# A change to a kernel

A Trainium2 kernel in raw Bass. Each change is traced through the code before it is run; then its result is given, and at the end why.

## The inputs

From the reference program:

~~~python
D_MODEL = 1024
BATCH = 1
SEQ = 256
DEPTH = 2
DEC_BATCH = 8
DEC_SEQ = 16
PAST_LEN = 512
CHUNK = 64
QBLK = 128
N_MIXERS = 2
N_MLA = (DEPTH + 1) // 2
N_RET = DEPTH // 2
MLA_HEADS = D_MODEL // 128
QK_NOPE = 128
QK_ROPE = 64
V_HEAD = 128
Q_LORA = 3 * D_MODEL // 8
KV_LORA = D_MODEL // 4
MLA_SCALE = (QK_NOPE + QK_ROPE) ** -0.5
RET_HEADS = 4
RET_DK = D_MODEL // RET_HEADS
RET_DV = 2 * D_MODEL // RET_HEADS
FFN_DIM = 256 * ((8 * D_MODEL // 3 + 255) // 256)
EPS = 1e-6
ROPE_THETA = 10000.0
kernel_name = 'mla_retention_macaron_stream_step'
_drawn_inputs = setup_inputs
def setup_inputs(seed: int = 0) -> dict:
    key = jax.random.key(seed)
    ks = iter(jax.random.split(key, 40))
    D, F = D_MODEL, FFN_DIM
    def nrm(shape, scale=1.0):
        return jax.random.normal(next(ks), shape, jnp.float32) * scale
    def gain(shape):
        return 1.0 + 0.01 * jax.random.normal(next(ks), shape, jnp.float32)
    return {
        'x_prompt': nrm((BATCH, SEQ, D)),
        'x_sample': nrm((DEC_BATCH, DEC_SEQ, D)),
        'cache_ckv': nrm((N_MLA, DEC_BATCH, PAST_LEN, KV_LORA)),
        'cache_kpe': nrm((N_MLA, DEC_BATCH, PAST_LEN, QK_ROPE)),
        'state_ret': nrm((N_RET, DEC_BATCH, RET_HEADS, RET_DK, RET_DV)),
        'norm_ffn1': gain((DEPTH, D)),
        'w_ffn1_gate': nrm((DEPTH, D, F), D ** -0.5),
        'w_ffn1_up': nrm((DEPTH, D, F), D ** -0.5),
        'w_ffn1_down': nrm((DEPTH, F, D), F ** -0.5),
        'norm_mix': gain((DEPTH, D)),
        'w_dq': nrm((N_MLA, D, Q_LORA), D ** -0.5),
        'q_norm': gain((N_MLA, Q_LORA)),
        'w_uq': nrm((N_MLA, Q_LORA, MLA_HEADS * (QK_NOPE + QK_ROPE)), Q_LORA ** -0.5),
        'w_dkv': nrm((N_MLA, D, KV_LORA + QK_ROPE), D ** -0.5),
        'kv_norm': gain((N_MLA, KV_LORA)),
        'w_uk': nrm((N_MLA, KV_LORA, MLA_HEADS, QK_NOPE), KV_LORA ** -0.5),
        'w_uv': nrm((N_MLA, KV_LORA, MLA_HEADS, V_HEAD), KV_LORA ** -0.5),
        'w_o_mla': nrm((N_MLA, MLA_HEADS * V_HEAD, D), (MLA_HEADS * V_HEAD) ** -0.5),
        'w_ret_in': nrm((N_RET, D, 2 * RET_HEADS * RET_DK + 2 * RET_HEADS * RET_DV), D ** -0.5),
        'ret_gn': gain((N_RET, RET_HEADS * RET_DV)),
        'w_ret_out': nrm((N_RET, RET_HEADS * RET_DV, D), (RET_HEADS * RET_DV) ** -0.5),
        'norm_ffn2': gain((DEPTH, D)),
        'w_ffn2_gate': nrm((DEPTH, D, F), D ** -0.5),
        'w_ffn2_up': nrm((DEPTH, D, F), D ** -0.5),
        'w_ffn2_down': nrm((DEPTH, F, D), F ** -0.5),
        'norm_final': gain((D,)),
    }
def setup_inputs(seed=0):
    import zlib
    import numpy as np
    out = dict(_drawn_inputs(seed))
    spreads = {}
    factors = {'norm_ffn1': 6.905,
     'norm_mix': 3.635,
     'q_norm': 8.0,
     'kv_norm': 5.83,
     'ret_gn': 64.0,
     'norm_ffn2': 21.911,
     'norm_final': 31.365}
    for name, (base, spread) in spreads.items():
        noise = np.random.default_rng([zlib.crc32(name.encode()), seed]).standard_normal(out[name].shape)
        drawn = base * np.exp(spread * noise) if base else spread * noise
        out[name] = jnp.asarray(drawn.astype(out[name].dtype))
    for name, factor in factors.items():
        out[name] = (out[name] * factor).astype(out[name].dtype)
    return out
~~~

## The kernel

This version passes the check below. Parts that the changes do not touch are left out, as marked.

~~~python
from contextlib import ExitStack
import concourse.bass as bass
import numpy as np
from concourse import mybir
from concourse.alu_op_type import AluOpType as ALU
F32 = mybir.dt.float32
F32R = mybir.dt.float32r
ACT = mybir.ActivationFunctionType
AX = mybir.AxisListType
P = 128
D_MODEL, SEQ, DEPTH, DEC_BATCH, DEC_SEQ, PAST_LEN = 1024, 256, 2, 8, 16, 512
CHUNK, QBLK = 64, 128
MLA_HEADS, NOPE, ROPE, Q_LORA, KV_LORA = D_MODEL // 128, 128, 64, 3 * D_MODEL // 8, D_MODEL // 4
# ... lines 14 to 17 left out
EPS = 1e-6
ROPE_THETA = 10000.0
T = SEQ + DEC_BATCH * DEC_SEQ
# ... lines 21 to 23 left out
KQ = Q_LORA // P
KV = KV_LORA // P
SLOT = 2 * KD * P
# ... lines 27 to 34 left out
NG = RET_GAIN + RET_HEADS * RET_DV // P + 3
N_NORMS = 3 * DEPTH + 1
STORES = 2 + TT + 1
HN = D_MODEL // 2
def stream_kernel(nc, a, out):
    ctx = ExitStack()
    with ctx:
        def sb(name, shape, dt=F32, where=ctx):
            return where.enter_context(nc.sbuf_tensor(name, shape, dt))
        def tile(t, i, n=T):
            flat = t[:, :, :].rearrange("p k n -> p (k n)")
            return flat[:, i * n:(i + 1) * n] if isinstance(i, int) else flat[:, bass.ds(i * n, n)]
# ... lines 47 to 49 left out
        def sem(name):
            if name not in sems:
                sems[name] = ctx.enter_context(nc.semaphore(name))
            return sems[name]
# ... lines 54 to 60 left out
        X = gains_x[:, NG:].rearrange("p (k n) -> p k n", k=KD)
        ident = sb("ident", [P, P])
        ones_r = sb("ones", [P, P], F32R)
        ones = ones_r[:, :].bitcast(F32)
# ... lines 65 to 68 left out
        root_y = sb("root_y", [P, 4])
# ... lines 70 to 115 left out
        def part_hi(act, c, s, turn, j):
# ... lines 117 to 119 left out
            half = slice(j * KD * P, (j + 1) * KD * P)
            act.activation(WH[:, s, half], RAW[:, s, half], ACT.Copy).then_inc(hi_done if j else sem("half_hi"), 1)
        def part_lo(dve, c, s, nth, j):
# ... lines 123 to 126 left out
            half = slice(j * KD * P, (j + 1) * KD * P)
# ... lines 128 to 135 left out
        def norm_tile_act(act, s, m, g, base=0, xh=XH):
            act.wait_ge(sem(f"x_ready{s}"), m + (base + 1))
            act.activation(tile(xh, m), tile(X, m), ACT.Copy, scale=g).then_inc(sem("xh"), 1)
        def norm_tile_dve(dve, s, m, g, xh=XH, xl=XL):
            dve.wait_ge(sem("xh"), m + (KD * s + 1))
            dve.scalar_tensor_tensor(tile(xl, m), tile(X, m), g, tile(xh, m).bitcast(F32),
                                     ALU.mult, ALU.subtract).then_inc(sem("xl"), 1)
        def norm_sums_pool(pool, s, base=0, tiles=KD):
            pool.wait_ge(sem(f"x_ready{s}"), base + 1)
            pool.tensor_tensor(acc[:, :], X[:, 0, :], X[:, 0, :], ALU.mult).then_inc(sem("acc"), 1)
            with pool.Fori(1, tiles) as m:
                pool.wait_ge(sem(f"x_ready{s}"), m + (base + 1))
                pool.wait_ge(sem("acc"), m + KD * s)
                pool.tensor_tensor(sq[:, 0, :], tile(X, m), tile(X, m), ALU.mult).then_inc(sem("sq"), 1)
                pool.wait_ge(sem("sq"), m + (KD - 1) * s)
                pool.tensor_tensor(acc[:, :], acc[:, :], sq[:, 0, :], ALU.add).then_inc(sem("acc"), 1)
        def square_act(act, s, m):
            if m >= 3:
                act.wait_ge(sem("acc"), KD * s + m - 1)
            act.activation(sq[:, m % 2, :] if m else acc[:, :], X[:, m, :], ACT.Square).then_inc(sem("sq" if m else "acc"), 1)
        def norm_adds_pool(pool, s):
            for m in range(1, KD):
                pool.wait_ge(sem("sq"), (KD - 1) * s + m)
                pool.wait_ge(sem("acc"), KD * s + m)
                pool.tensor_tensor(acc[:, :], acc[:, :], sq[:, m % 2, :], ALU.add).then_inc(sem("acc"), 1)
        def sum_hi_act(act, s):
            act.wait_ge(sem("acc"), KD * (s + 1))
            act.activation(acch[:, :], acc[:, :], ACT.Copy).then_inc(sem("acc_hi"), 1)
        def sum_lo_dve(dve, s):
            dve.wait_ge(sem("acc_hi"), s + 1)
            dve.tensor_tensor(accl[:, :], acc[:, :], acch[:, :].bitcast(F32), ALU.subtract).then_inc(sem("acc_lo"), 1)
        def sum_bank(s):
            return norm_ps if s else gate_ps[1]
        def norm_sum_pe(pe, s):
            pe.wait_ge(sem("acc_lo"), s + 1)
            ps = sum_bank(s)
# ... lines 172 to 178 stand in the diff
        def norm_root_dve(dve, s):
            dve.wait_ge(sem("root_done"), s + 1)
            dve.reciprocal(rsb[:, 0:T], var[:, :]).then_inc(sem("rs"), 1)
# ... lines 182 to 192 left out
        def start_sp(sp):
            for k in range(KD):
# ... lines 195 to 199 left out
                        sp.dma_start(piece(RAW, k)[:, c * 2 * P:(c + 1) * 2 * P], a["w_first"][:, k, c * 2 * P:(c + 1) * 2 * P])\
                          .then_inc(raw_in[s], 16)
                else:
# ... lines 203 to 209 stand in the diff
            act.wait_ge(*((raw_in[k // KS], 32) if is_last(k) else (sem(f"x_in{k}"), 32) if k else (sem("piece_in"), 16)))
            act.activation(piece(WH, k), piece(RAW, k), ACT.Copy).then_inc(hi_done if is_last(k) else sem("piece_hi"), 1)
        def piece_lo(dve, k):
            dve.wait_ge(*((hi_done, k // KS + 1) if is_last(k) else (sem("piece_hi"), pieces_before(k) + 1)))
            dve.tensor_tensor(piece(WL, k), piece(RAW, k), piece(WH, k).bitcast(F32), ALU.subtract)\
               .then_inc(lo_done if is_last(k) else sem("piece_lo"), 1)
        def start_act(act):
            for k in range(ON_ACT):
                load_frames(act, k)
            def square(k):
                act.activation(Y[:, k, :] if k else acc[:, :], X[:, k, :], ACT.Square).then_inc(sem("sq" if k else "acc"), 1)
            for k in range(KD):
# ... lines 222 to 228 left out
                act.activation(XH[:, k, :], X[:, k, :], ACT.Copy, scale=gain(k)).then_inc(sem("xh"), 1)
# ... lines 230 to 232 left out
            for k in range(KS, KD):
                square(k)
            sum_hi_act(act, 0)
# ... lines 236 to 243 stand in the diff
                dve.wait_ge(sem("acc"), k)
                dve.tensor_tensor(acc[:, :], acc[:, :], Y[:, k, :], ALU.add).then_inc(sem("acc"), 1)
            dve.wait_ge(sem("x_in0"), 16)
            dve.tensor_scalar(XH[:, 0, :], X[:, 0, :], gain(0), None, ALU.mult).then_inc(sem("xh"), 1)
# ... lines 248 to 250 left out
            for k in range(1, KS):
                add(k)
# ... lines 253 to 259 left out
        class Ffn:
# ... lines 261 to 281 left out
            def load_gate(self, sp, i, j):
                cols = bass.ds((2 * i + j) * P, P)
                load(sp, self.c0 + j + 2 * i, (self.c0 + j) % 2, [((0, KD * P), self.wg[:, :, cols]),
                                                                  ((KD * P, 2 * KD * P), self.wu[:, :, cols])])
            def sp(self, sp):
# ... lines 287 to 297 left out
                with sp.Fori(0, KD) as m:
                    for j in (0, 1):
                        c = self.c1 + j + 2 * m
                        k0, k1 = j * HALF, j * HALF + HALF // 2
                        cols = bass.ds(m * P, P)
# ... lines 303 to 392 left out
            def pe_down_rows(self, pe):
# ... lines 394 to 426 left out
                for half in (0, 1):
                    products(N_DOWN - 2, TT - 1, half, False)
                    products(N_DOWN - 1, TT - 1, half, True).then_inc(sem("y_acc"), 1)
            def act(self, act):
                def gate_pair(i, widths):
                    for j in (0, 1):
# ... lines 433 to 441 left out
                        act.activation(tile(AH, n), au[:, j, :], ACT.Copy, scale=self.a_scale).then_inc(self.ah_done, 1)
                if self.first:
# ... lines 444 to 447 left out
                    for j in (0, 1):
                        act.wait_ge(self.act_done, j + 1)
                        act.activation(AH[:, j, :], au[:, j, :], ACT.Copy).then_inc(self.ah_done, 1)
# ... lines 451 to 456 left out
                def split(m, j, width):
                    if width:
                        split_hi(act, self.c1 + 2 + j + 2 * m, (self.c1 + j) % 2, (self.c1 + j) // 2 + 1 + m, width)
# ... lines 460 to 466 stand in the diff
                    return
                with act.Fori(0, KD - 1) as m:
                    split(m, 0, HALF * P)
                    split(m, 1, HALF * P)
                    normalise(m)
                split(KD - 1, 0, self.next_widths[0])
                normalise(KD - 1)
                sum_hi_act(act, self.s + 1)
                split(KD - 1, 1, self.next_widths[1])
                if not self.root_later:
                    norm_root_act(act, self.s + 1)
            def dve(self, dve):
                def gate_pair(i, widths):
                    for j in (0, 1):
# ... lines 481 to 497 left out
                        if self.last:
                            dve.scalar_tensor_tensor(tile(AL, n), au[:, j, :], self.a_scale, tile(AH, n).bitcast(F32),
                                                     ALU.mult, ALU.subtract).then_inc(self.al_done, 1)
                        else:
                            dve.tensor_tensor(tile(AL, n), au[:, j, :], tile(AH, n).bitcast(F32), ALU.subtract).then_inc(self.al_done, 1)
# ... lines 503 to 561 left out
        def end_act(act):
            for t in range(TT):
                for half in (0, 1):
                    act.wait_ge(sem("y_acc"), t + 1 if t < TT - 1 else TT + half)
                    act.activation(y_squares[half], y_acc[t][half][:, :], ACT.Square, accum_out=ys[:, half, t:t + 1]).then_inc(sem("y_sq"), 1)
# ... lines 567 to 572 left out
            act.activation(y_rows[:, TT - 1, 0:HN], y_rows[:, TT - 1, 0:HN], ACT.Copy, scale=ys[:, 3, TT - 1:TT]).then_inc(sem("y_scaled"), 1)
            act.wait_ge(sem("y_scaled"), 1)
            act.dma_start(out["y"][(TT - 1) * P:T, 0:HN], y_rows[:, TT - 1, 0:HN]).then_inc(sem("stored"), 16)
        def end_dve(dve):
            gain_rows = last_ffn.gain_rows()
            dve.wait_ge(sem("g_rows_in"), 16)
            for t in range(TT):
                dve.wait_ge(sem("y_sq"), 2 * t + 1)
                dve.tensor_scalar(ys[:, 2, t:t + 1], ys[:, 0, t:t + 1], 1.0 / D_MODEL, EPS, ALU.mult, ALU.add).then_inc(sem("y_bias"), 1)
# ... lines 582 to 584 left out
                dve.reciprocal(ys[:, 3, t:t + 1], ys[:, 3, t:t + 1]).then_inc(sem("y_inverse"), 1)
                dve.wait_ge(sem("y_inverse"), t + 1)
                for half in (0, 1) if t < TT - 1 else (1,):
                    cols = slice(half * HN, (half + 1) * HN)
# ... lines 589 to 598 left out
        NC = PAST_LEN // P
        HQ = MLA_HEADS * DEC_SEQ
        PAST, NEW = slice(0, PAST_LEN), slice(PAST_LEN, PAST_LEN + P)
# ... lines 602 to 629 stand in the diff
                pe_sin = sb("pe_sin", [P, T], F32, r1)
                pe_swap = sb("pe_swap", [P, T], F32, r1)
                rq = sb("rq", [P, T], F32, r1)
# ... lines 633 to 635 left out
                ckv = sb("ckv", [P, KV, T], F32, r1)
# ... lines 637 to 651 left out
        class Mla:
# ... lines 653 to 663 left out
            def sp(self, sp):
# ... lines 665 to 681 left out
                for g in range(KD // 2):
                    load(sp, c + 7 + g, (c + 7 + g) % 2, [(first, wo[:, :, 2 * g * P:(2 * g + 1) * P]),
                                                          (second, wo[:, :, (2 * g + 1) * P:(2 * g + 2) * P])])
                    if g == 1:
                        sp.dma_start(wukT[:, :, :], a["w_ukT"]).then_inc(sem("wukT_in"), 16)
                        for b in range(2):
# ... lines 688 to 695 stand in the diff
                sp.wait_ge(sem("m_rope"), 3 + 3 * 4)
                sp.dma_start(out["new_ckv"], ckvT).then_inc(sem("stored"), 16)
                sp.dma_start(out["new_kpe"], kpT[0:ROPE, :]).then_inc(sem("stored"), 16)
                for b in range(NCB - 1):
                    sp.dma_start(cc[:, b, :, :], a["ckv"][b]).then_inc(sem(f"cc_in{b}"), 16)
                for b in range(2, DEC_BATCH + 1):
                    if b < DEC_BATCH:
                        sp.wait_ge(*((sem("m_sscores"), 2 * (b - N_KT + 1)) if b >= N_KT else (sem("m_keys"), MLA_HEADS)))
                        self.load_keys(sp, b)
                    if b == 3:
                        sp.wait_ge(sem("m_prTurned"), MLA_HEADS)
# ... lines 707 to 710 left out
            def pe(self, pe):
# ... lines 712 to 736 left out
                for g in range(4):
                    q, s = 3 + g, (c0 + 3 + g) % 2
                    pe.wait_ge(lo_done, c0 + q + 1)
                    for part in range(3):
                        ps = (gate_ps, up_ps, down_ps)[part][q % 2]
                        def w(Wt, k):
                            lo = (2 * k + part if part < 2 else 2 * KQ + k) * P
# ... lines 744 to 782 left out
            def pe_prompt(self, pe):
                pe.wait_ge(sem("ident_in"), 16)
                pe.wait_ge(sem("wuv_in"), 16)
                def values(i):
                    kt_, half = i // 2, i % 2
# ... lines 788 to 799 left out
                def keys(h):
# ... lines 801 to 825 left out
                    mm.then_inc(sem("m_scores"), 1)
# ... lines 827 to 849 left out
                def sample_queries(i):
                    ps = gate_ps[i % 2]
                    if i == 0:
                        pe.wait_ge(sem("m_kn"), MLA_HEADS)
                        pe.wait_ge(sem("wukT_in"), 16)
                    if i >= 2:
                        pe.wait_ge(sem("m_lat"), KV * (i - 1))
# ... lines 857 to 881 left out
                mix(MLA_HEADS - 2)
                turn(MLA_HEADS - 1)
                self.sample_scores(pe, 0)
                mix(MLA_HEADS - 1)
                self.sample_scores(pe, 1)
                new_rows()
            VAL_BANKS = (norm_ps, misc_ps, down_ps[1], down_ps[0])
# ... lines 889 to 896 stand in the diff
                if b == 1:
                    pe.wait_ge(sem("m_ol"), MLA_HEADS - 1)
                if b < 2:
                    pe.wait_ge(sem("m_exp"), 2 * (MLA_HEADS - 1 + b))
                else:
# ... lines 902 to 917 stand in the diff
                    for k in range(NC):
                        mm = pe.transpose(gate_ps[0][:, k * P:(k + 1) * P], ps_[:, b % 2, k * P:(k + 1) * P], ident[:, :])
                    mm.then_inc(sem("m_psTurned"), 1)
                def mix(b):
# ... lines 922 to 926 left out
                    if b == 1:
                        pe.wait_ge(sem("m_ol"), MLA_HEADS)
# ... lines 929 to 951 left out
                pe.wait_ge(sem("m_olat"), DEC_BATCH)
                value_out(0, 0)
                value_out(4, 0)
                pe.wait_ge(sem("m_olat"), DEC_BATCH + 1)
# ... lines 956 to 960 left out
            def act(self, act):
                def swap(n):
# ... lines 963 to 965 left out
                    for lo in range(0 if n else ROPE, P, ROPE):
                        mid, hi = lo + ROPE // 2, lo + ROPE
# ... lines 968 to 980 left out
                act.activation(acch[:, :], acc_kv[:, :], ACT.Copy).then_inc(sem("m_sum_hi"), 1)
                swap(0)
                for q in range(3, 6):
# ... lines 984 to 986 left out
                    if q == 3:
                        act.wait_ge(sem("m_sskv"), 1)
                        act.wait_ge(sem("m_rq"), 1)
                        act.activation(var[:, 0:T], norm_ps[:, 0:T], ACT.Sqrt, bias=root_y[:, 3:4], scale=1.0 / KV_LORA).then_inc(sem("m_var_kv"), 1)
# ... lines 991 to 997 left out
                def new_rows():
                    act.wait_ge(sem("m_tok_turned"), 1)
                    act.activation(tok[:, :], down_ps[1][:, 0:KV_LORA], ACT.Copy).then_inc(sem("m_tok"), 1)
                def sample_queries(i):
                    act.wait_ge(sem("m_qlat"), i + 1)
                    ps = gate_ps[i % 2]
                    for t in range(KV):
                        act.activation(lat[:, t, :, 2 * i:2 * i + 2, :].rearrange("p b e q -> p e b q"),
                                       ps[:, t * 2 * P:(t + 1) * 2 * P].rearrange("p (e b q) -> p e b q", e=2, b=DEC_BATCH),
                                       ACT.Copy).then_inc(sem("m_lat"), 1)
                def keys(h):
                    act.wait_ge(sem("m_keys"), h + 1)
                    if h >= 2:
                        act.wait_ge(sem("m_scores"), h - 1)
                    act.activation(kn[:, h % 2, :], gate_ps[1 - h % 2][:, 0:SEQ], ACT.Copy).then_inc(sem("m_kn"), 1)
                def mixed(h):
                    act.wait_ge(sem("m_mixed"), h + 1)
                    act.activation(XH[:, h, 0:SEQ], (norm_ps, misc_ps)[h % 2][:, 0:SEQ], ACT.Copy).then_inc(sem("m_oh"), 1)
                def turned(h):
                    act.wait_ge(sem("m_prTurned"), h + 1)
                    if h == 0:
                        act.wait_ge(sem("m_rope"), 3 + 3 * 4)
                    if h >= 2:
# ... lines 1021 to 1027 stand in the diff
                    for blk in range(NP):
                        n = (blk + 1) * QBLK
                        act.activation(pr[:, h % 2, at:at + n], up_ps[h % 2][:, at:at + n], ACT.Exp,
# ... lines 1031 to 1033 left out
                keys(0)
                swap(4)
                keys(1)
# ... lines 1037 to 1041 left out
                for i in range(2, MLA_HEADS + 1):
                    if i < MLA_HEADS:
                        keys(i)
# ... lines 1045 to 1048 left out
                        mixed(i - 3)
                    turned(i - 2)
                    exps(i - 1)
# ... lines 1052 to 1061 stand in the diff
                    if b >= 2:
                        act.wait_ge(sem("m_smixed"), b - 1)
                    act.activation(psT[:, b % 2, NEW], gate_ps[1][:, 0:P], ACT.Copy).then_inc(sem("m_psT"), 1)
                    act.wait_ge(sem("m_psTurned"), 2 * b + 2)
                    act.activation(psT[:, b % 2, PAST], gate_ps[0][:, :], ACT.Copy).then_inc(sem("m_psT"), 1)
                for b in range(DEC_BATCH):
                    if b == 1:
# ... lines 1069 to 1075 stand in the diff
                    for j, (dst, src) in enumerate(((slice(0, HP), sa[:, 0:HP]), (slice(HP, PAST_LEN), sb_[:, 0:HP]),
# ... lines 1077 to 1082 stand in the diff
                    act.wait_ge(sem("m_vout"), i + 1)
                    act.activation(XH[:, 4 * i:4 * i + 4, SEQ:T], down_ps[i][:, :].rearrange("p (h n) -> p h n", h=4),
                                   ACT.Copy).then_inc(sem("m_oh"), 1)
# ... lines 1086 to 1098 left out
            def dve(self, dve):
# ... lines 1100 to 1102 left out
                for q in range(3):
                    for part in range(2):
                        t = 2 * q + part
                        if t == 5:
                            dve.wait_ge(sem("m_var_q"), 1)
                            dve.reciprocal(rq[:, :], var[:, 0:T]).then_inc(sem("m_rq"), 1)
                            self.look_dve(dve, q)
                            dve.wait_ge(sem("m_sum_hi"), 2)
                            dve.tensor_tensor(accl[:, :], acc_kv[:, :], acch[:, :].bitcast(F32), ALU.subtract).then_inc(sem("m_sum_lo"), 1)
# ... lines 1112 to 1116 left out
                    if q == 1:
                        dve.wait_ge(sem("m_sum_hi"), 1)
                        dve.tensor_tensor(accl[:, :], acc_q[:, :], acch[:, :].bitcast(F32), ALU.subtract).then_inc(sem("m_sum_lo"), 1)
# ... lines 1120 to 1123 left out
                def turned_by_sin(n):
# ... lines 1125 to 1129 left out
                    lo = 0 if n else ROPE
                    dve.tensor_tensor(pe_sin[lo:P, :], pe_swap[lo:P, :], msin[lo:P, :], ALU.mult).then_inc(sem("m_turn_read"), 1)
                dve.wait_ge(sem("m_rq"), 1)
                for g in range(4):
# ... lines 1134 to 1151 left out
                    if g == 1:
                        dve.wait_ge(sem("m_var_kv"), 1)
                        dve.reciprocal(rkv[:, :], var[:, 0:T]).then_inc(sem("m_rkv"), 1)
                self.look_dve(dve, 5)
                def mixed(b):
                    dve.wait_ge(sem("m_smixed"), b + 1)
                    dve.tensor_copy(lat[:, :, b, :, :].rearrange("p t h q -> p t (h q)"),
                                    self.MIX[b % 2][:, 0:KV * P].rearrange("p (t n) -> p t n", t=KV))\
                       .then_inc(sem("m_olat"), 1)
                def mixed_lo(h):
                    dve.wait_ge(sem("m_oh"), h + 1)
                    dve.tensor_tensor(XL[:, h, 0:SEQ], (norm_ps, misc_ps)[h % 2][:, 0:SEQ], XH[:, h, 0:SEQ].bitcast(F32),
                                      ALU.subtract).then_inc(sem("m_ol"), 1)
                for h in range(MLA_HEADS):
                    if h >= 2:
                        mixed_lo(h - 2)
                    dve.wait_ge(sem("m_scores"), h + 1)
                    at = 0
# ... lines 1170 to 1178 stand in the diff
                        turned_by_sin(4)
                    if h in (2, 3):
                        part_lo(dve, c0 + 8, (c0 + 8) % 2, 1, h - 2)
                    dve.wait_ge(sem("m_exp"), 2 * (h + 1))
                    dve.reciprocal(stat[:, h % 2, 6:8], stat[:, h % 2, 4:6]).then_inc(sem("m_inv"), 1)
# ... lines 1184 to 1189 left out
                        at += n
                mixed_lo(MLA_HEADS - 2)
                for b in range(DEC_BATCH):
# ... lines 1193 to 1208 stand in the diff
                    if b >= 3:
                        mixed(b - 3)
                for b in range(DEC_BATCH - 3, DEC_BATCH - 1):
                    mixed(b)
                b = DEC_BATCH - 1
                for t in range(KV):
                    dve.wait_ge(sem("m_smixed"), DEC_BATCH + t)
                    dve.tensor_copy(lat[:, t, b, :, :].rearrange("p h q -> p (h q)"), self.LAST_MIX[t][:, t * P:(t + 1) * P])\
                       .then_inc(sem("m_olat"), 1)
                for i in range(2):
                    dve.wait_ge(sem("m_oh"), MLA_HEADS + i + 1)
                    dve.tensor_tensor(XL[:, 4 * i:4 * i + 4, SEQ:T], down_ps[i][:, :].rearrange("p (h n) -> p h n", h=4),
                                      XH[:, 4 * i:4 * i + 4, SEQ:T].bitcast(F32), ALU.subtract).then_inc(sem("m_ol"), 1)
# ... lines 1222 to 1238 left out
            def pool(self, pool):
                pool.wait_ge(multiplied, self.c0)
                pool.wait_ge(sem("acc"), KD * (self.s + 1))
                pool.memset(qp[ROPE:P, :, :], 0.0).then_inc(sem("m_mask"), 1)
                pool.memset(kpT[ROPE:P, :], 0.0).then_inc(sem("m_mask"), 1)
                for blk in range(NP):
                    row, q0 = MASK_ROW[blk], blk * QBLK
                    pool.wait_ge(sem("m_mask"), 2 + 2 * blk)
                    pool.memset(qp[row:row + 1, :, q0:q0 + CHUNK], 1.0).then_inc(sem("m_mask"), 1)
                    pool.wait_ge(sem("m_mask"), 3 + 2 * blk)
                    pool.memset(kpT[row:row + 1, q0 + CHUNK:q0 + QBLK], -1e30).then_inc(sem("m_mask"), 1)
                pool.wait_ge(sem("m_mask"), 2 + 2 * NP)
                for name, src, n, total, ready in (("q", cq, KQ, acc_q, 0), ("kv", ckv, KV, acc_kv, KQ)):
                    for t in range(n):
# ... lines 1253 to 1258 left out
                        if t:
                            pool.wait_ge(sem(f"m_sq_{name}"), t)
                            pool.tensor_tensor(total[:, :], total[:, :], sq[:, 0, :], ALU.add).then_inc(sem(f"m_acc_{name}"), 1)
                for n in range(5):
# ... lines 1263 to 1271 left out
                    for lo, dst in outs:
                        pool.tensor_tensor(dst, pe_cos[lo:lo + ROPE, :], pe_sin[lo:lo + ROPE, :], ALU.add)\
                            .then_inc(sem("m_rope"), 1 if len(outs) == 2 else 2)
                pool.wait_ge(sem("m_rope"), 3 + 3 * 4)
                sample = qp[:, :, SEQ:T].rearrange("p h (b q) -> p b h q", b=DEC_BATCH)
# ... lines 1277 to 1296 stand in the diff
        PAIRS = DEC_BATCH // 2
        N_NEW = D * (DEC_BATCH + 1)
        HC = 4 * P + P + 8
        DECAY, XI, ZETA = slice(0, 4 * P), slice(4 * P, 5 * P), 5 * P
        G16 = ZETA + 4
        with ExitStack() as r:
            rturn = sb("rturn", [P, 2, T], F32, r)
            with ExitStack() as r1:
# ... lines 1305 to 1318 left out
            st = sb("st", [P, DEC_BATCH, D, HV], F32, r)
# ... lines 1320 to 1806 left out
        whole, half = (SLOT, SLOT), (0, 0)
# ... lines 1808 to 1869 left out
INPUTS = ["state_ret", "w_ffn1_gate", "w_ffn1_up", "w_ffn1_down", "w_dq", "w_uq", "w_dkv",
# ... lines 1871 to 1879 left out
def kernel(**inputs):
# ... lines 1881 to 1883 left out
    arrays = {f"{n}_dram": np.ascontiguousarray(inputs[n]) for n in INPUTS}
    frames = np.concatenate([np.asarray(inputs["x_prompt"])[0], np.asarray(inputs["x_sample"]).reshape(-1, D_MODEL)])
    tiles = tiles_first(frames)
    arrays["x_dram"] = np.ascontiguousarray(tiles[:, 1:, :])
    arrays["gains_x_dram"] = np.ascontiguousarray(np.concatenate(
        [rows_on_partitions(np.asarray(inputs[n])[li] if li is not None else np.asarray(inputs[n])) for n, li in GAINS]
        + [np.zeros((P, 3), np.float32), tiles[:, 0, :]], axis=1))
    ckv, kpe = np.asarray(inputs["cache_ckv"])[0], np.asarray(inputs["cache_kpe"])[0]
    first = np.stack([np.asarray(inputs[f"w_ffn1_{n}"])[0][:, :2 * P] for n in ("gate", "up")])
    arrays["w_first_dram"] = np.ascontiguousarray(
        first.reshape(2, KD, P, 2, P).transpose(2, 1, 3, 0, 4).reshape(P, KD, 4 * P))
# ... lines 1895 to 1902 stand in the diff
    a = {n[:-5]: nc.dram_tensor(n, x.shape, mybir.dt.from_np(x.dtype), kind="ExternalInput").ap()
         for n, x in arrays.items()}
    out = {n: nc.dram_tensor(f"{n}_dram", shape, F32, kind="ExternalOutput").ap() for n, shape in OUTPUTS}
    stream_kernel(nc, a, out)
    r = run_bass_kernel_spmd(nc, [arrays], core_ids=[0]).results[0]
    y = r["y_dram"]
    new_ckv = r["new_ckv_dram"].transpose(2, 1, 0).reshape(T, KV_LORA)
    new_kpe = r["new_kpe_dram"].T
    return (y[:SEQ].reshape(1, SEQ, D_MODEL), y[SEQ:].reshape(DEC_BATCH, DEC_SEQ, D_MODEL),
            new_ckv[:SEQ].reshape(1, 1, SEQ, KV_LORA), new_kpe[:SEQ].reshape(1, 1, SEQ, ROPE), r["new_state_prompt_dram"],
            new_ckv[SEQ:].reshape(1, DEC_BATCH, DEC_SEQ, KV_LORA), new_kpe[SEQ:].reshape(1, DEC_BATCH, DEC_SEQ, ROPE),
            r["new_state_sample_dram"])
~~~

## The check

Each version is built for the chip and then run in the instruction-level simulator with its race detector on. The run must end, and the outputs must be finite and agree with the reference within bounds. A version can fail by a data race, a semaphore race, a deadlock, NaN or inf, wrong values, a read of memory that it has not written, or a refusal by the build. The simulator fills memory that was never written with NaN and refuses most reads of bytes that still belong to an earlier tile. The race detector takes semaphore waits and drains, with what follows from them, as order. Queue order serves between TensorE's matmuls and transposes, except in the row-tile case below; on another engine it does not order a compute instruction's write after an earlier compute instruction's read, whatever the distance. It also counts as data races, when nothing orders them, two engines on one PSUM bank and 32-partition quadrant, reads included; two matmuls from different row tiles of one tiling mode into one bank and quadrant; and two Pool instructions in which different Q7 cores both read or both write the same 16 partitions, the cores being counted from each operand's start partition. A wait on an engine's compute instruction covers its earlier compute instructions. Most reads of SBUF or PSUM bytes last written under another tensor's name are refused, padding included.

## Change 1, to the kernel above

~~~diff
--- before.py
+++ after.py
@@ -172,7 +172,7 @@
             pe.matmul(ps[:, 0:T], ones_r[:, :], acch[:, :], start=True, stop=False)
             pe.matmul(ps[:, 0:T], ones_r[:, :], accl[:, :], start=False, stop=True).then_inc(sem("sum_done"), 1)
         def norm_root_act(act, s):
-            act.wait_ge(sem("eps_set"), 1)
+            act.wait_ge(sem("consts_set"), 2)
             act.wait_ge(sem("sum_done"), s + 1)
             act.activation(var[:, :], sum_bank(s)[:, 0:T], ACT.Sqrt, bias=root_y[:, 3:4], scale=1.0 / D_MODEL)\
                 .then_inc(sem("root_done"), 1)
@@ -203,7 +203,7 @@
                     sp.dma_start(piece(RAW, k), a["w_first"][:, k, :]).then_inc(sem(f"x_in{k}" if k else "piece_in"), 16)
             sp.dma_start(ident[:, :], a["c_ident"]).then_inc(sem("ident_in"), 16)
         def start_pe(pe):
-            pe.wait_ge(sem("ones_set"), 1)
+            pe.wait_ge(sem("consts_set"), 1)
             for _ in range(9):
                 pe.matmul(misc_ps[:, 0:P], ones[:, :], ones[:, :], start=True, stop=True)
         def piece_hi(act, k):
@@ -236,8 +236,8 @@
             split_hi(act, 3, 1, 1, SLOT)
             norm_root_act(act, 0)
         def start_pool(pool):
-            pool.memset(ones, 1.0).then_inc(sem("ones_set"), 1)
-            pool.memset(root_y[:, 3:4], EPS).then_inc(sem("eps_set"), 1)
+            pool.memset(ones, 1.0).then_inc(sem("consts_set"), 1)
+            pool.memset(root_y[:, 3:4], EPS).then_inc(sem("consts_set"), 1)
         def start_dve(dve):
             def add(k):
                 dve.wait_ge(sem("sq"), k)
@@ -460,7 +460,7 @@
                 def normalise(m):
                     norm_tile_act(act, self.s + 1, m, gain(m + KD * (self.s + 1)))
                 if self.last:
-                    act.wait_ge(sem("eps_set"), 1)
+                    act.wait_ge(sem("consts_set"), 2)
                     act.activation(root_y[:, 0:1], root_y[:, 3:4], ACT.Sqrt).then_inc(sem("y_rooted"), 1)
                     for c in range(self.c1 + 2, self.c1 + N_DOWN):
                         split_hi(act, c, c % 2, c // 2, SLOT)
@@ -602,28 +602,42 @@
         LR = KV_LORA + ROPE
         HP = PAST_LEN // 2
         KW = HP + DEC_SEQ
-        KT = KV * (PAST_LEN + DEC_SEQ)
+        KEYS = PAST_LEN + DEC_SEQ
+        KT = (KV + 1) * KEYS
+        SPLIT = 2
+        N_SPLIT = DEC_BATCH - SPLIT
         MASK_ROW = (ROPE, ROPE + 32)
         with ExitStack() as r:
             mtab = sb("mtab", [P, 2 * T], F32, r)
             mcos, msin = mtab[:, 0:T], mtab[:, T:2 * T]
-            shared = sb("shared", [P, MLA_HEADS * T + KV * D_MODEL], F32, r)
+            widths = (MLA_HEADS * T + KV * D_MODEL, MLA_HEADS * T + MLA_HEADS * KV_LORA, 2 * KT, KV * DEC_BATCH * MLA_HEADS * DEC_SEQ)
+            with ExitStack() as r0:
+                whole = sb("whole", [P, sum(widths)], F32, r0)
+            with ExitStack() as r0:
+                split = sb("split", [P, sum(widths)], F32R, r0)
+            (shared, late, kt, lat), (shared_r, late_r, kt_r, lat_r) = (
+                [x[:, sum(widths[:i]):sum(widths[:i + 1])] for i in range(4)] for x in (whole, split))
+            r.enter_context(nc.sbuf_tensor("whole_held", [P, sum(widths)], F32))
             qn = shared[:, 0:MLA_HEADS * T].rearrange("p (h n) -> p h n", h=MLA_HEADS)
             wuk = shared[:, MLA_HEADS * T:].rearrange("p (k n) -> p k n", k=KV)
             ps_ = shared[:, 0:2 * (PAST_LEN + P)].rearrange("p (s n) -> p s n", s=2)
-            qp = sb("qp", [P, MLA_HEADS, T], F32, r)
+            qp = late[:, 0:MLA_HEADS * T].rearrange("p (h n) -> p h n", h=MLA_HEADS)
+            wukT = late[:, MLA_HEADS * T:].rearrange("p (h n) -> p h n", h=MLA_HEADS)
             kall = sb("kall", [P, KV + 1, T], F32, r)
             ckvT, kpT = kall[:, 0:KV, :], kall[:, KV, :]
             tok = sb("tok", [P, KV_LORA], F32, r)
-            kt = sb("kt", [P, 2, KT + KW], F32, r)
-            key_tiles = (kt[:, 0, :], kt[:, 1, :], shared[:, MLA_HEADS * T:MLA_HEADS * T + KT + KW])
-            N_KT = len(key_tiles)
-            ktc = [x[:, 0:KT].rearrange("p (t n) -> p t n", t=KV) for x in key_tiles]
-            ktp = [x[:, KT:KT + KW] for x in key_tiles]
+            def key_tiles(kt, shared):
+                places = (kt[:, 0:KT], kt[:, KT:], shared[:, MLA_HEADS * T:MLA_HEADS * T + KT])
+                return [x.rearrange("p (t n) -> p t n", t=KV + 1) for x in places]
+            keys_in, key_lo = key_tiles(kt, shared), key_tiles(kt_r, shared_r)
+            N_KT = len(keys_in)
+            key_hi = [late_r[:, i * KT:(i + 1) * KT].rearrange("p (t n) -> p t n", t=KV + 1) for i in range(2)]
+            rot_q = late_r[:, 2 * KT:2 * KT + N_SPLIT * P].rearrange("p (b n) -> p b n", b=N_SPLIT)
+            lat_hi = shared_r[:, 2 * (PAST_LEN + P):2 * (PAST_LEN + P) + KV * N_SPLIT * P].rearrange("p (t b n) -> p t b n", t=KV, b=N_SPLIT)
+            lat_lo = lat_r.rearrange("p (t b n) -> p t b n", t=KV, b=DEC_BATCH)
+            lat = lat.rearrange("p (t b h q) -> p t b h q", t=KV, b=DEC_BATCH, h=MLA_HEADS)
             wuv = sb("wuv", [P, KV, D_MODEL], F32, r)
-            wukT = sb("wukT", [P, MLA_HEADS, KV_LORA], F32, r)
             qps = sb("qps", [P, DEC_BATCH, MLA_HEADS, DEC_SEQ], F32, r)
-            lat = sb("lat", [P, KV, DEC_BATCH, MLA_HEADS, DEC_SEQ], F32, r)
             with ExitStack() as r1:
                 pe_raw = sb("pe_raw", [P, T], F32, r1)
                 pe_cos = sb("pe_cos", [P, T], F32, r1)
@@ -688,8 +702,7 @@
                             self.load_keys(sp, b)
                 self.sp_attention(sp)
             def load_keys(self, sp, b):
-                sp.dma_start(ktc[b % N_KT][:, :, 0:PAST_LEN], a["ckvT"][b]).then_inc(sem(f"kt_in{b % N_KT}"), 16)
-                sp.dma_start(ktp[b % N_KT][:, 0:HP], a["kpeT"][b]).then_inc(sem(f"kt_in{b % N_KT}"), 16)
+                sp.dma_start(keys_in[b % N_KT][:, :, 0:PAST_LEN], a["keysT"][b]).then_inc(sem(f"kt_in{b % N_KT}"), 16)
             def sp_attention(self, sp):
                 sp.wait_ge(multiplied, self.c0 + 7)
                 sp.wait_ge(sem("m_ckvT"), KV)
@@ -889,8 +902,12 @@
             SA, SB, MIX = up_ps, (down_ps[0], norm_ps), (down_ps[1], misc_ps)
             LAST_MIX = (misc_ps, norm_ps)
             def sample_scores(self, pe, b):
-                pe.wait_ge(sem(f"kt_in{b % N_KT}"), 32 * (b // N_KT + 1))
-                pe.wait_ge(sem("m_kt_new"), 2 * (b + 1))
+                if b < SPLIT:
+                    pe.wait_ge(sem(f"kt_in{b}"), 16)
+                    pe.wait_ge(sem("m_kt_new"), 2 * (b + 1))
+                else:
+                    pe.wait_ge(sem("m_key_lo"), b - SPLIT + 1)
+                    pe.wait_ge(sem("m_query_lo"), b - SPLIT + 2)
                 if b == 0:
                     pe.wait_ge(sem("m_qps"), DEC_BATCH)
                     pe.wait_ge(sem("m_lat"), 4 * KV)
@@ -902,16 +919,26 @@
                     pe.wait_ge(sem("m_sexp"), 3 * (b - 1))
                 q0, q1, qr = (x.rearrange("p h q -> p (h q)") for x in (lat[:, 0, b, :, :], lat[:, 1, b, :, :], qps[:, b, :, :]))
                 sa, sb_ = self.SA[b % 2][:, 0:KW], self.SB[b % 2][:, 0:HP]
-                latent, rotated = ktc[b % N_KT], ktp[b % N_KT]
+                if b >= SPLIT:
+                    n, hi, lo = b - SPLIT, key_hi[b % 2], key_lo[b % N_KT]
+                    for ps, cols in ((sa, slice(HP, KEYS)), (sb_, slice(0, HP))):
+                        for t in range(KV):
+                            pe.matmul(ps, lat_hi[:, t, n, :], hi[:, t, cols], start=(t == 0), stop=False)
+                            pe.matmul(ps, lat_hi[:, t, n, :], lo[:, t, cols], start=False, stop=False)
+                            pe.matmul(ps, lat_lo[:, t, b, :], hi[:, t, cols], start=False, stop=False)
+                        pe.matmul(ps, rot_q[:, n, :], hi[:, KV, cols], start=False, stop=False)
+                        pe.matmul(ps, rot_q[:, n, :], lo[:, KV, cols], start=False, stop=True).then_inc(sem("m_sscores"), 1)
+                    return
+                latent, rotated = keys_in[b], keys_in[b][:, KV, :]
                 pe.matmul(sa, q0, latent[:, 0, HP:], start=True, stop=False)
                 pe.matmul(sa, q1, latent[:, 1, HP:], start=False, stop=False)
                 pe.matmul(sb_, q0, latent[:, 0, 0:HP], start=True, stop=False)
                 pe.matmul(sb_, q1, latent[:, 1, 0:HP], start=False, stop=False)
-                pe.matmul(sa, qr[0:ROPE, :], rotated[0:ROPE, :], start=False, stop=True).then_inc(sem("m_sscores"), 1)
+                pe.matmul(sa, qr[0:ROPE, :], rotated[0:ROPE, HP:], start=False, stop=True).then_inc(sem("m_sscores"), 1)
                 pe.matmul(sb_, qr[ROPE:P, :], rotated[ROPE:P, 0:HP], start=False, stop=True).then_inc(sem("m_sscores"), 1)
             def pe_sample(self, pe):
                 def turn(b):
-                    pe.wait_ge(sem("m_ps"), b + 1)
+                    pe.wait_ge(sem("m_ps"), 3 * (b + 1))
                     if b:
                         pe.wait_ge(sem("m_psT"), 2 * b)
                     pe.transpose(gate_ps[1][:, 0:P], ps_[:, b % 2, NEW], ident[:, :]).then_inc(sem("m_psTurned"), 1)
@@ -1021,7 +1048,7 @@
                         act.wait_ge(sem("m_mixed"), h - 1)
                     act.activation(prT[:, h % 2, :], down_ps[h % 2][:, 0:SC], ACT.Copy).then_inc(sem("m_prT"), 1)
                 def exps(h):
-                    act.wait_ge(sem("m_negmax"), h + 1)
+                    act.wait_ge(sem("m_negmax"), 3 * (h + 1))
                     if h >= 2:
                         act.wait_ge(sem("m_prTurned"), h - 1)
                     at = 0
@@ -1052,10 +1079,26 @@
                     if i < 4:
                         c = self.c0 + 8
                         part_hi(act, c, c % 2, c // 2, i % 2)
+                def keys_hi(b):
+                    act.wait_ge(sem(f"kt_in{b % N_KT}"), 16 * (b // N_KT + 1))
+                    act.wait_ge(sem("m_kt_new"), 2 * (b + 1))
+                    if b == SPLIT:
+                        act.wait_ge(sem("m_scores"), MLA_HEADS)
+                        act.wait_ge(sem("m_qps"), DEC_BATCH)
+                    elif b >= SPLIT + 2:
+                        act.wait_ge(sem("m_sscores"), 2 * (b - 1))
+                    act.activation(key_hi[b % 2][:, :, :], keys_in[b % N_KT][:, :, :], ACT.Copy).then_inc(sem("m_split"), 1)
+                def queries_hi(lo, hi):
+                    act.activation(lat_hi[:, :, lo - SPLIT:hi - SPLIT, :],
+                                   lat[:, :, lo:hi, :, :].rearrange("p t b h q -> p t b (h q)"), ACT.Copy).then_inc(sem("m_split"), 1)
                 sample_queries(2)
                 sample_queries(3)
                 mixed(MLA_HEADS - 2)
                 turned(MLA_HEADS - 1)
+                keys_hi(SPLIT)
+                act.wait_ge(sem("m_lat"), 4 * KV)
+                queries_hi(SPLIT, SPLIT + 3)
+                act.activation(rot_q[:, :, :], qps[:, SPLIT:, :, :].rearrange("p b h q -> p b (h q)"), ACT.Copy).then_inc(sem("m_split"), 1)
                 mixed(MLA_HEADS - 1)
                 def turned_probs(b):
                     act.wait_ge(sem("m_psTurned"), 2 * b + 1)
@@ -1069,7 +1112,7 @@
                         new_rows()
                     if b >= 2:
                         turned_probs(b - 2)
-                    act.wait_ge(sem("m_snegmax"), b + 1)
+                    act.wait_ge(sem("m_snegmax"), 4 * (b + 1))
                     act.wait_ge(sem("m_zero"), b + 1)
                     sa, sb_ = self.SA[b % 2], self.SB[b % 2]
                     new = PAST_LEN + b * DEC_SEQ
@@ -1077,6 +1120,10 @@
                                                     (slice(new, new + DEC_SEQ), sa[:, HP:KW]))):
                         act.activation(ps_[:, b % 2, dst], src, ACT.Exp, bias=stat[:, b % 2, 2:3], scale=MLA_SCALE,
                                        accum_out=stat[:, b % 2, 4 + j:5 + j]).then_inc(sem("m_sexp"), 1)
+                    if SPLIT + b + 1 < DEC_BATCH:
+                        keys_hi(SPLIT + b + 1)
+                    if b == 1:
+                        queries_hi(SPLIT + 3, DEC_BATCH)
                 turned_probs(DEC_BATCH - 2)
                 turned_probs(DEC_BATCH - 1)
                 for i in range(2):
@@ -1170,9 +1217,9 @@
                     for blk in range(NP):
                         n = (blk + 1) * QBLK
                         dve.tensor_reduce(stat[:, h % 2, blk:blk + 1], up_ps[h % 2][:, at:at + n], AX.X, ALU.max)\
-                           .then_inc(sem("m_max"), 1)
+                           .then_inc(sem("m_negmax"), 1)
                         at += n
-                    dve.wait_ge(sem("m_max"), 2 * (h + 1))
+                    dve.wait_ge(sem("m_negmax"), 3 * h + 2)
                     dve.tensor_scalar(stat[:, h % 2, 2:4], stat[:, h % 2, 0:2], -MLA_SCALE, None, ALU.mult)\
                        .then_inc(sem("m_negmax"), 1)
                     if h == 0:
@@ -1193,16 +1240,21 @@
                     st = stat[:, b % 2, :]
                     for j, (ps, n) in enumerate(((self.SA[b % 2], KW), (self.SB[b % 2], HP))):
                         dve.wait_ge(sem("m_sscores"), 2 * b + 1 + j)
-                        dve.tensor_reduce(st[:, j:j + 1], ps[:, 0:n], AX.X, ALU.max).then_inc(sem("m_smax"), 1)
-                    dve.wait_ge(sem("m_smax"), 3 * b + 2)
-                    dve.tensor_tensor(st[:, 3:4], st[:, 0:1], st[:, 1:2], ALU.max).then_inc(sem("m_smax"), 1)
-                    dve.wait_ge(sem("m_smax"), 3 * b + 3)
+                        dve.tensor_reduce(st[:, j:j + 1], ps[:, 0:n], AX.X, ALU.max).then_inc(sem("m_snegmax"), 1)
+                    dve.wait_ge(sem("m_snegmax"), 4 * b + 2)
+                    dve.tensor_tensor(st[:, 3:4], st[:, 0:1], st[:, 1:2], ALU.max).then_inc(sem("m_snegmax"), 1)
+                    dve.wait_ge(sem("m_snegmax"), 4 * b + 3)
                     dve.tensor_scalar(st[:, 2:3], st[:, 3:4], -MLA_SCALE, None, ALU.mult).then_inc(sem("m_snegmax"), 1)
+                    if b < N_SPLIT:
+                        n = b + SPLIT
+                        dve.wait_ge(sem("m_split"), (1, 4, 5, 7, 8, 9)[b])
+                        dve.tensor_tensor(key_lo[n % N_KT][:, :, :], keys_in[n % N_KT][:, :, :], key_hi[n % 2][:, :, :].bitcast(F32),
+                                          ALU.subtract).then_inc(sem("m_key_lo"), 1)
                     dve.wait_ge(sem("m_sexp"), 3 * (b + 1))
-                    dve.tensor_reduce(st[:, 7:8], st[:, 4:7], AX.X, ALU.add).then_inc(sem("m_sinv"), 1)
-                    dve.wait_ge(sem("m_sinv"), 2 * b + 1)
-                    dve.reciprocal(st[:, 8:9], st[:, 7:8]).then_inc(sem("m_sinv"), 1)
-                    dve.wait_ge(sem("m_sinv"), 2 * b + 2)
+                    dve.tensor_reduce(st[:, 7:8], st[:, 4:7], AX.X, ALU.add).then_inc(sem("m_ps"), 1)
+                    dve.wait_ge(sem("m_ps"), 3 * b + 1)
+                    dve.reciprocal(st[:, 8:9], st[:, 7:8]).then_inc(sem("m_ps"), 1)
+                    dve.wait_ge(sem("m_ps"), 3 * b + 2)
                     dve.tensor_scalar(ps_[:, b % 2, :], ps_[:, b % 2, :], st[:, 8:9], None, ALU.mult).then_inc(sem("m_ps"), 1)
                     if b == 0:
                         mixed_lo(MLA_HEADS - 1)
@@ -1277,20 +1329,43 @@
                 for b in range(0, DEC_BATCH, 2):
                     for row in (0, ROPE):
                         pool.tensor_copy(qps[row:row + ROPE, b:b + 2, :, :], sample[0:ROPE, b:b + 2]).then_inc(sem("m_qps"), 1)
-                for b in range(DEC_BATCH):
-                    pool.wait_ge(*((sem("m_zero"), b) if b else (sem("m_qps"), DEC_BATCH)))
+                def new_keys(b):
                     if b >= N_KT:
                         pool.wait_ge(sem("m_sscores"), 2 * (b - N_KT + 1))
                     elif b == N_KT - 1:
                         pool.wait_ge(sem("m_keys"), MLA_HEADS)
                     new = slice(SEQ + b * DEC_SEQ, SEQ + (b + 1) * DEC_SEQ)
-                    pool.tensor_copy(ktc[b % N_KT][:, :, PAST_LEN:], ckvT[:, :, new]).then_inc(sem("m_kt_new"), 1)
-                    pool.tensor_copy(ktp[b % N_KT][:, HP:KW], kpT[:, new]).then_inc(sem("m_kt_new"), 1)
+                    tile_ = keys_in[b % N_KT]
+                    pool.tensor_copy(tile_[:, 0:KV, PAST_LEN:], ckvT[:, :, new]).then_inc(sem("m_kt_new"), 1)
+                    pool.tensor_copy(tile_[:, KV, PAST_LEN:], kpT[:, new]).then_inc(sem("m_kt_new"), 1)
+                def zeros(b):
                     if b == 0:
                         pool.wait_ge(sem("m_qlat"), 4)
                     if b >= 2:
                         pool.wait_ge(sem("m_psTurned"), 2 * (b - 1))
                     pool.memset(ps_[:, b % 2, NEW], 0.0).then_inc(sem("m_zero"), 1)
+                def queries_lo(b):
+                    n = b - SPLIT
+                    if n == 0:
+                        pool.wait_ge(sem("m_split"), 3)
+                        pool.wait_ge(sem("m_zero"), 2)
+                        pool.tensor_tensor(rot_q[ROPE:P, :, :], qps[ROPE:P, SPLIT:, :, :].rearrange("p b h q -> p b (h q)"),
+                                           rot_q[ROPE:P, :, :].bitcast(F32), ALU.subtract).then_inc(sem("m_query_lo"), 1)
+                        pool.wait_ge(sem("m_query_lo"), 1)
+                    elif n == 3:
+                        pool.wait_ge(sem("m_split"), 6)
+                    pool.tensor_tensor(lat_lo[:, :, b, :], lat[:, :, b, :, :].rearrange("p t h q -> p t (h q)"),
+                                       lat_hi[:, :, n, :].bitcast(F32), ALU.subtract).then_inc(sem("m_query_lo"), 1)
+                pool.wait_ge(sem("m_qps"), DEC_BATCH)
+                for b in range(SPLIT + 1):
+                    new_keys(b)
+                zeros(0)
+                zeros(1)
+                for b in range(SPLIT, DEC_BATCH):
+                    if b > SPLIT:
+                        new_keys(b)
+                    queries_lo(b)
+                    zeros(b)
                 norm_adds_pool(pool, self.s + 1)
         HV, E, D = RET_DV, RET_DV // P, RET_DK // P
         PAIR = 2 * DEC_SEQ
@@ -1895,8 +1970,9 @@
     half = PAST_LEN // 2
     arrays["ckv_dram"] = np.ascontiguousarray(ckv.reshape(DEC_BATCH, PAST_LEN // P, P, KV_LORA).transpose(0, 2, 1, 3))
     turned = ckv.transpose(0, 2, 1).reshape(DEC_BATCH, KV, P, PAST_LEN).transpose(0, 2, 1, 3)
-    arrays["ckvT_dram"] = np.ascontiguousarray(np.concatenate([turned[..., half:], turned[..., :half]], axis=3))
-    arrays["kpeT_dram"] = np.ascontiguousarray(np.concatenate([kpe[:, :half].transpose(0, 2, 1), kpe[:, half:].transpose(0, 2, 1)], axis=1))
+    rotated = np.tile(kpe.transpose(0, 2, 1), (1, 2, 1)).reshape(DEC_BATCH, P, 1, PAST_LEN)
+    keys = np.concatenate([turned, rotated], axis=2)
+    arrays["keysT_dram"] = np.ascontiguousarray(np.concatenate([keys[..., half:], keys[..., :half]], axis=3))
     arrays["g_rows_dram"] = np.ascontiguousarray(np.broadcast_to(np.asarray(inputs["norm_final"]).reshape(1, D_MODEL), (P, D_MODEL)))
     arrays["w_ukT_dram"] = np.ascontiguousarray(np.asarray(inputs["w_uk"])[0].transpose(2, 1, 0))
     arrays.update({f"{n}_dram": x for n, x in constants().items()})
~~~

### Trace

1. The diff, in order:
- norm_root_act: `eps_set` 1 becomes `consts_set` 2.
- start_pe: `ones_set` 1 becomes `consts_set` 1.
- start_pool: both memsets increment `consts_set`.
- last-FFN ACT: waits on `consts_set` 2.
- Buffers: `shared`, `late` (qp, wukT), `kt` and `lat` become views of `whole` (F32), with an F32R alias `split`. Key tiles are [P, 3, 528], so KT = 1584. New: `key_hi`, `key_lo`, `rot_q`, `lat_hi`, `lat_lo`.
- load_keys: one DMA of 16.
- sample_scores: for b >= 2, waits on `m_key_lo` and `m_query_lo`, then F32R products.
- turn: `m_ps` 3(b+1). exps: `m_negmax` 3(h+1).
- ACT: adds keys_hi, queries_hi and the rot_q copy, counted by `m_split`; `m_snegmax` 4(b+1).
- DVE: `m_max`, `m_smax` and `m_sinv` merged into other counts; adds key_lo.
- Pool: loop split into new_keys, zeros and queries_lo.
- Host: `keysT` replaces two arrays.

2. `consts_set`. Both increments come from Pool memsets, ones first and root_y second. A wait for 1 needs ones; a wait for 2 needs both. Could the second increment meet the wait for 1 first? Both sit on one engine, and a wait on an engine's compute instruction covers its earlier compute instructions. Closed.

3. Merged DVE counts. `m_negmax`: two reduces per head give 3h+2, the scale gives 3h+3, and exps waits 3(h+1). `m_snegmax`: reduces 4b+1 and 4b+2, max 4b+3, scale 4b+4; ACT waits 4(b+1). `m_ps`: sum 3b+1, reciprocal 3b+2, scale 3b+3; turn waits 3(b+1). All agree.

4. Space. The old sum was 5120 + 3072 + 2656 + 2048 + 2048 = 14944 floats per partition. The new one is 5120 + 5120 + 3168 + 2048 = 15456, a growth of 2 KiB. The total cannot be formed from the printed lines.

5. Overlays. `key_hi[0]` is late 0:1584, inside qp (0:3072). keys_hi(2) waits `m_scores` 8 and `m_qps` 8, so both kinds of qp reader have finished. `key_hi[1]` is 1584:3168 and `rot_q` is 3168:3936; both reach wukT. ACT waits `m_lat` 8 before rot_q, and its `m_lat` increments follow `m_qlat` waits, so the wukT products are done. `lat_hi` is shared 1280:2816, in qn, covered by the same waits. The third key tile starts at shared 3072, in wuk; new_keys(2) and the load wait `m_keys` 8.

6. Names. keys_in is filled under `whole` by the DMA (columns 0:512) and by Pool (512:528), then read under `whole` by keys_hi and DVE. DVE writes key_lo under `split`, and PE reads it under `split`. lat_lo is written by Pool under `split`; mixed(b), and for the last b the `LAST_MIX` copies, rewrite those bytes under `whole` before the value products. No cross-name read is visible.

7. `m_split` on ACT: keys_hi(2) is 1, queries_hi(2,5) is 2, rot_q is 3, keys_hi(3) is 4, keys_hi(4) is 5, queries_hi(5,8) is 6, and keys_hi(5), (6), (7) are 7, 8, 9. DVE's tuple (1,4,5,7,8,9) matches for n = 2..7. Pool's waits for 3 and 6 match too.

8. First trip of the ring. Pool issues new_keys(0), (1), (2), giving `m_kt_new` 6, then zeros(0), zeros(1), then queries_lo(2) after `m_split` 3. keys_hi(2) needs `m_kt_new` 6, available before any zeros. Is keys_hi(3), in ACT trip b=0, reachable? It needs `m_kt_new` 8, from new_keys(3). That follows zeros(2), which waits `m_psTurned` 2, the end of turn(0). turn(0) needs `m_ps` 3, which needs `m_sexp` 3, and the exps of trip 0 precede keys_hi(3). turn(0) has no `m_psT` wait because of `if b:`. So this trip has no cycle.

9. ACT trip b=1. Its order is `new_rows()`, no turned_probs because of `if b >= 2`, the waits `m_snegmax` 8 and `m_zero` 2, three Exps (`m_sexp` 6), then `keys_hi(SPLIT + b + 1)` = keys_hi(4). That call waits `act.wait_ge(sem("m_kt_new"), 2 * (b + 1))` = 10. new_keys adds 2 per call, so 10 requires new_keys(4).

10. Pool reaches new_keys(4) only after its trip b=3: new_keys(3), queries_lo(3), zeros(3). zeros(3) has `pool.wait_ge(sem("m_psTurned"), 2 * (b - 1))` = 4. Each turn increments `m_psTurned` twice (the NEW transpose, then the last of the NC transposes), so 4 is the end of turn(1).

11. turn(1) on PE begins with `m_ps` 6, which can be met because `m_sexp` 6 has arrived. Then comes `if b: pe.wait_ge(sem("m_psT"), 2 * b)` = 2. The increments of `m_psT` are the two copies in turned_probs. turned_probs(0) is issued by ACT in trip b=2, after keys_hi(4) of trip b=1 in the same queue.

12. The cycle is: ACT at keys_hi(4) waits for Pool's new_keys(4); Pool stands at zeros(3), waiting for PE's turn(1); PE's turn(1) waits for turned_probs(0); and that sits behind keys_hi(4) on ACT. Could another increment break it? `m_kt_new` comes only from new_keys and `m_psTurned` only from turn, the prompt's transposes using `m_prTurned`. The omitted lines 922 to 951 set PE's order of turn, scores and mix, but no order there supplies `m_psT`. The Trainium skill's hang page names exactly this cause, an unsatisfiable set of semaphore waits.

13. Did the earlier form have the cycle? Its Pool loop had the same zeros wait, but ACT waited only on `m_zero` b+1 at trip b. zeros(1) has no `m_psTurned` wait, and in trip b=2 turned_probs(0) precedes the `m_zero` 3 wait. The cycle comes from the new `m_kt_new` wait on ACT together with new_keys(4) queued behind zeros(3).

14. Remaining places. key_hi reuse: keys_hi(4) waits `m_sscores` 6, the end of scores(2). Loads for b >= 3 wait for scores(b-3). rot_q holds high parts in rows 0:64 and residues in rows 64:128, against doubled rotated keys. For new columns, rows 64:128 come from kpT, whose final content depends on omitted lines; at most a residue term is affected. Nothing here fails with certainty before trip b=1.

15. Weighing. The four-way wait closes on every schedule, early in the sample attention, before any output comparison. No certain build refusal or race is visible ahead of it. The forecast is that ACT, Pool and PE stop with `m_kt_new` at 8, `m_psTurned` at 2 and `m_psT` at 0.

Verdict before the run: it deadlocks (chance of passing: 3 in 100).

### Result

The version deadlocked.

~~~text
DeadlockException: Deadlock detected!
simulate(): machine quiescent with 39 timeline(s) still parked — deadlock:
  core 0 I-1505: parked on SemWait { wait: SyncWait { sync_type: semaphore, id: 166, ant_name: Some("m_kt_new"), wait_mode: sem_ge_imm, wait_value: Some(10), wait_reg: None }, receive_overhead_ns: 4 }
  core 0 I-191: parked on SemWait { wait: SyncWait { sync_type: semaphore, id: 147, ant_name: Some("m_olat"), wait_mode: sem_ge_imm, wait_value: Some(1), wait_reg: None }, receive_overhead_ns: 0 }
  core 0 I-2911: parked on SemWait { wait: SyncWait { sync_type: semaphore, id: 169, ant_name: Some("m_split"), wait_mode: sem_ge_imm, wait_value: Some(5), wait_reg: None }, receive_overhead_ns: 7 }
[cut]
~~~

## Trying a fix

Step 12 found it: I-1505, parked on `m_kt_new` 10, is `keys_hi(4)`; `m_split` 5 is DVE's trip 2. The cut list's `m_olat` 1 is likely SP's left-out wait, which would hold SP's later key loads. Key copies and loads must run one trip earlier.

~~~diff
--- before.py
+++ after.py
@@ -712,8 +712,10 @@
                 for b in range(NCB - 1):
                     sp.dma_start(cc[:, b, :, :], a["ckv"][b]).then_inc(sem(f"cc_in{b}"), 16)
+                sp.wait_ge(sem("m_keys"), MLA_HEADS)
+                self.load_keys(sp, N_KT - 1)
                 for b in range(2, DEC_BATCH + 1):
-                    if b < DEC_BATCH:
-                        sp.wait_ge(*((sem("m_sscores"), 2 * (b - N_KT + 1)) if b >= N_KT else (sem("m_keys"), MLA_HEADS)))
-                        self.load_keys(sp, b)
+                    if b + 1 < DEC_BATCH:
+                        sp.wait_ge(sem("m_sscores"), 2 * (b + 2 - N_KT))
+                        self.load_keys(sp, b + 1)
                     if b == 3:
                         sp.wait_ge(sem("m_prTurned"), MLA_HEADS)
@@ -1363,7 +1365,7 @@
                 zeros(1)
                 for b in range(SPLIT, DEC_BATCH):
-                    if b > SPLIT:
-                        new_keys(b)
                     queries_lo(b)
+                    if b + 1 < DEC_BATCH:
+                        new_keys(b + 1)
                     zeros(b)
                 norm_adds_pool(pool, self.s + 1)
~~~

`new_keys(4)` now precedes `zeros(3)`, so `m_kt_new` reaches 10 without turn(1). Each key load moves ahead of one left-out SP wait but still waits for the scores that free its tile, so counts per tile and space stay unchanged. The order of PE's left-out loop is inferred. Values or a name refusal in the new split products, which the deadlock hid, remain the main risk; a pass is somewhat likelier than not. Chance of passing: 60 in 100.

The patched version passed the check.

The pass confirms the patched version as a whole; it was not run on a chip. By the printed code the Pool hunk removes the ring; neither hunk was run alone. The SP hunk rests on a guess at left-out lines, so "loads must run one trip earlier" is unproven, and it queues SP's later transfers behind newer scores. "Each key load" is too wide: `load_keys(2)` keeps its place and its `m_keys` wait, `load_keys(4)` passes the printed `m_prTurned` wait, and `load_keys(3)` and `load_keys(5)` pass no left-out wait.

## Why change 1 failed

The deciding rule comes from the code: a wait holds everything queued behind it, so what a consumer awaits may not stand behind a wait that needs the same consumer's later work. Before the change ACT's sample trips waited on no count of `new_keys`, which protected this order. The Trainium skill on debugging hangs lists an unsatisfiable set of semaphore waits as a cause, so a chip would hang too (not run).

The trace in hindsight. The forecast was right. Steps 9 to 12 decided it, and their counts hold. The message confirms the wait at `keys_hi(4)`.

Step 13 is too wide in "ACT waited only on `m_zero` b+1 at trip b": the old code also had `act.wait_ge(sem("m_snegmax"), b + 1)`. Its conclusion stands, since no wait in ACT's old sample trips was on `m_kt_new`. Step 15's "four-way wait" is a miscount: the ring has three semaphore waits, one each on ACT, Pool and PE, joined by queue order, on Pool as well as on ACT.

PE standing at `turn(1)` (steps 11, 12) rests partly on left-out lines of PE's order; `m_psT` stays 0 either way. Space in step 4 and the kpT rows in step 14 were left open; the pass of the patched version settles them for the check.

To carry over. When work added to one engine's loop waits for another engine's product, check whether the producer's queue reaches that product before a wait that depends on the consumer's later work, in the same trip or a later one.
